# A change to a kernel

A Trainium2 kernel in raw Bass. Each change is traced through the code before it is run; then its result is given, and at the end why.

## The inputs

From the reference program:

~~~python
D_MODEL = 1024
BATCH = 1
SEQ = 1024
DEPTH = 1
GRID_W = 64
CTX_LEN = 256
D_MIX = D_MODEL
D_MLSTM = D_MIX // 2
D_CONV = D_MIX - D_MLSTM
M_HEADS = 4
V_DIM = D_MLSTM // M_HEADS
QK_DIM = V_DIM // 2
D_QK = M_HEADS * QK_DIM
N_GATES = 4 * M_HEADS
CHUNK = 128
CONV_WIDTH = 31
N_EXPERTS = 64
TOP_K = 8
D_EXPERT = D_MODEL // 4
D_SHARED = D_EXPERT
ROUTE_SCALE = 2.5
EXPERT_BLOCK = 128
EPS = 1e-6
IN_SPLITS = (D_QK, 2 * D_QK, 2 * D_QK + D_MLSTM, 2 * D_QK + 2 * D_MLSTM,
             2 * D_QK + 2 * D_MLSTM + N_GATES, 2 * D_QK + 2 * D_MLSTM + N_GATES + D_CONV)
D_IN = 2 * D_QK + 2 * D_MLSTM + N_GATES + 2 * D_CONV
CHUNK_2 = 64
LEFT_CHUNKS = 8
BAND = LEFT_CHUNKS + 1
ATTN_HEADS = 8
HEAD_DIM = 64
D_ATTN = ATTN_HEADS * HEAD_DIM
MAX_REL = 256
REL_FUTURE = CHUNK_2 - 1
N_REL = REL_FUTURE + MAX_REL + 1
D_SSM = D_MODEL // 2
SSM_GROUP = 16
SSM_GROUPS = D_SSM // SSM_GROUP
SSM_STATE = 64
STEP_MIN = 0.001
STEP_MAX = 0.1
N_BRANCH = 2
N_GROUPS = 4
TOP_K_2 = 2
def setup_inputs(seed=0):
    out = dict(first_inputs(seed))
    for name, value in second_inputs(seed + 1).items():
        if name != "x":
            out[name + "_2"] = value
    return out
def setup_inputs(seed=0):
    import zlib
    import numpy as np
    out = dict(_drawn_inputs(seed))
    spreads = {}
    factors = {'conv_ln_b': 2.819,
     'mix_norm_gain_2': 3.657,
     'b_gate_2': 8.0,
     'q_gain_2': 8.0,
     'k_gain_2': 5.985,
     'rel_bias_2': 5.44,
     'ssm_lambda_re_2': 64.0,
     'ssm_log_step_2': 18.887,
     'ssm_b_re_2': 31.728,
     'ssm_b_im_2': 24.624,
     'ssm_c_re_2': 28.848,
     'ssm_c_im_2': 24.952,
     'b_glu_2': 23.275,
     'group_bias_2': 46.705,
     'expert_bias_2': 33.413,
     'ssm_lambda_im_2': 6.289,
     'ffn_norm_gain_2': 4.721}
    for name, (base, spread) in spreads.items():
        noise = np.random.default_rng([zlib.crc32(name.encode()), seed]).standard_normal(out[name].shape)
        drawn = base * np.exp(spread * noise) if base else spread * noise
        out[name] = jnp.asarray(drawn.astype(out[name].dtype))
    for name, factor in factors.items():
        out[name] = (out[name] * factor).astype(out[name].dtype)
    return out
~~~

## The kernel

This version passes the check below. Parts that the changes do not touch are left out, as marked.

~~~python
import math
from contextlib import ExitStack
import concourse.bass as bass
from concourse import mybir
F32 = mybir.dt.float32
F32R = mybir.dt.float32r
I32 = mybir.dt.int32
ACT = mybir.ActivationFunctionType
ALU = mybir.AluOpType
AX_X = mybir.AxisListType.X
P = 128
D = 1024
KD = D // P
T = 1024
NT = T // P
# ... lines 16 to 36 left out
    def __init__(self, nc, name):
        self.sem, self.n = nc.alloc_semaphore(name), 0
    def then(self, ins):
        self.n += 1
        return ins.then_inc(self.sem, 1)
    def wait(self, eng):
        eng.wait_ge(self.sem, self.n)
    def link(self, eng, ins):
        self.then(ins)
        self.wait(eng)
# ... lines 47 to 50 left out
    s.nc, s.A, s.out = nc, A, out
    sb = lambda name, shape, dt=F32: nc.alloc_sbuf_tensor(name, shape, dt)
    s.psum = nc.alloc_psum_tensor("psum", [P, 8 * 512], F32)
    s.bank = [s.psum[:, i * 512:(i + 1) * 512] for i in range(8)]
    s.ident = sb("ident", [P, P])
# ... lines 56 to 58 left out
    s.vec = sb("vec", [P, P])
# ... lines 60 to 68 left out
    with nc.sbuf_tensor("hT_cut", [P, KD, T], F32) as s.hT_cut:
        pass
    s.hT = sb("hT", [P, KD, T])
    s.x_sums = sb("x_sums", [P, NT])
    s.act_c = Chain(nc, "act_own")
    s.dve_c = Chain(nc, "dve_own")
# ... lines 75 to 80 left out
def sem(s, name):
    s.sems.append(s.nc.alloc_semaphore(name))
    return s.sems[-1]
# ... lines 84 to 93 left out
    def __init__(self, s):
        self.s = s
        sb = lambda n: s.mixer.enter_context(s.nc.sbuf_tensor(n, [P, self.ALL], F32))
        self.ss, self.rs = sb("norm_ss"), sb("norm_rs")
        self.landed = [sem(s, f"norm_landed{i}") for i in range(self.ALL)]
        self.summed_a, self.summed_v, self.inverted, self.rooted = (sem(s, f"norm_{x}") for x in ("summed_a", "summed_v", "inverted", "rooted"))
        self.scaled_a, self.scaled_v = sem(s, "norm_scaled_a"), sem(s, "norm_scaled_v")
        self.turned, self.moved_a, self.moved_v = (sem(s, f"norm_{x}") for x in ("turned", "moved_a", "moved_v"))
# ... lines 102 to 119 left out
        tiles = self.part(part)
        return ap[:, tiles.start:tiles.stop]
    def inverse(self, dve, part):
        c, half = self.s.dve_c, self.part(part).stop // 2
# ... lines 124 to 128 left out
    def root(self, act, part):
        act.wait_ge(self.inverted, part + 1)
        act.activation(self.columns(self.rs, part), self.columns(self.ss, part), ACT.Sqrt).then_inc(self.rooted, 1)
# ... lines 132 to 140 left out
        tiles = range(NC) if g == 0 else range(NC + 4 * (g - 1), NC + 4 * g)
# ... lines 142 to 183 left out
    nc, A = s.nc, s.A
# ... lines 185 to 195 left out
        w_src = A["w_ada"][0].rearrange("(k p) (s n) -> s p k n", p=P, n=D)
# ... lines 197 to 302 left out
    def __init__(self, s, at, slots, products, part, gain_row):
        self.s, self.at, self.slots, self.products, self.part, self.gain_row = s, at, slots, products, part, gain_row
        self.product_ready, self.added = sem(s, "ada_product_ready"), sem(s, "ada_added")
        self.ada_in = [sem(s, f"ada_in{i}") for i in range(2)]
        self.rows_in, self.gain_in = sem(s, "ada_rows_in"), [sem(s, f"ada_gain_in{i}") for i in range(2)]
        self.ada_used, self.finished = sem(s, "ada_used"), sem(s, "ada_finished")
    def load(self, pool):
        A, s = self.s.A, self.s
# ... lines 311 to 365 left out
        section, half = 2 + j // 2, j % 2
# ... lines 367 to 382 left out
    last = [entry for i, part in enumerate((("gb", 3, 0), ("ga", 3, 0), ("gb", 3, 1), ("ga", 3, 1))) for entry in (part, ("gate", i, 0))]
# ... lines 384 to 392 left out
def stage_project(s):
    nc, A = s.nc, s.A
    plan = project_plan()
    by_act = ("kt", "gb")
    place = []
# ... lines 398 to 400 left out
        place.append(count[kind in by_act])
    first = {kind: min(i for i, p in enumerate(plan) if p[0] == kind) for kind in ("qk", "v", "kt", "gt", "o", "ga", "gb")}
    last_of = {kind: max(i for i, p in enumerate(plan) if p[0] == kind) for kind in ("qk", "v", "kt", "gt", "o", "ga", "gb")}
    gated = [i for i, entry in enumerate(plan) if entry[0] == "ga"]
    with nc.sbuf_tensor("b_gt", [P, 2, N_GT], F32) as b_gt:
        weights, ring, w_ready = s.mixer_weights, s.mixer_weights.ring, s.mixer_weights.ready
        w_in = A["w_in"][0].rearrange("(k p) n -> p k n", p=P)
# ... lines 408 to 413 left out
        with nc.Block() as block, nc.sbuf_tensor("w_gt", [P, KD, N_GT], F32) as w_gt, \
                nc.sbuf_tensor("ada_part", [P, 2, 512], F32) as part, \
                nc.sbuf_tensor("ada_gain", [P, 2, 512], F32) as gain_row:
# ... lines 417 to 579 left out
    def __init__(self, s):
        self.s = s
        room = s.hcT.rearrange("p k c -> p (k c)")
        self.V = {n: room[:, i * NCOL:(i + 1) * NCOL].rearrange("p (j d h) -> p j d h", j=STEPS, d=2) for i, n in enumerate(self.NAMES)}
        self.ET = room[0:NCOL, 1024:1024 + 3 * P].rearrange("p (c n) -> p c n", c=3)
        self.abs_ready, self.logs_ready, self.lf_ready = (sem(s, f"g_{x}") for x in ("abs_ready", "logs_ready", "lf_ready"))
        self.e_ready, self.e_max, self.scans_ready, self.mt_ready, self.exps_ready = (
            sem(s, f"g_{x}") for x in ("e_ready", "e_max", "scans_ready", "mt_ready", "exps_ready"))
# ... lines 588 to 605 left out
        c.link(act, act.activation(AB, AB, ACT.Exp, scale=-1.0))
# ... lines 607 to 665 left out
    def __init__(self, s):
        self.ring = s.nc.alloc_sbuf_tensor_at("w_ring", [P, 2, KD, 512], F32, offset=self.AT)
        self.w_in = s.A["w_in"][0].rearrange("(k p) n -> p k n", p=P)
        self.ready = {k: sem(s, f"w_{k}_in") for k in ("qk", "v", "gt", "o", "gab0", "gab1")}
    def load(self, sp, slot, c0, name, to=0, n=512):
# ... lines 671 to 700 left out
def stage_mlstm(s):
# ... lines 702 to 716 left out
    with ExitStack() as stack:
# ... lines 718 to 732 left out
        both = lambda first: s.psum[:, first * 512:(first + 2) * 512].rearrange("p (i n) -> p i n", i=2)
        out_banks = lambda v: 2 + 2 * (v % 2)
        with nc.Block() as block:
# ... lines 736 to 821 left out
            def _(act):
                def exps(g):
                    j, d, _ = pairs[P0 + 2 * g]
                    act.wait_ge(masked, g + 1)
                    for h in range(H1):
                        one = decay[:, g % 2, h, :]
# ... lines 828 to 861 left out
            def _(dve):
# ... lines 863 to 883 left out
                def mask(g):
# ... lines 885 to 898 left out
                for p, (j, d, k) in enumerate(pairs):
# ... lines 900 to 904 left out
                    if v >= 0:
# ... lines 906 to 914 left out
                        first = j < (bwd_tile(t) if not d else t + NC)
# ... lines 916 to 943 left out
def stage_mix(s):
    nc = s.nc
    N, NU = 512, NT // 2
    h_inv, h_root, h_ready, turned, moved_v, moved_a = (sem(s, f"x_{x}") for x in ("h_inv", "h_root", "h_ready", "turned", "moved_v", "moved_a"))
    half = lambda u, k: s.bank[4 + 2 * (u % 2) + k // 2][:, (k % 2) * 2 * P:(k % 2 + 1) * 2 * P]
    to_hT = lambda u, k: s.hT[:, k, u * 2 * P:(u + 1) * 2 * P]
    gain = lambda k: s.vec[:, VEC["norm_g"] + k:VEC["norm_g"] + k + 1]
    with nc.Block() as block:
# ... lines 952 to 964 left out
        def _(dve):
            c = s.dve_c
            hs = s.hs[:, :]
            def move(u):
                dve.wait_ge(turned, 2 * u + 1)
                for k in range(2):
                    dve.tensor_scalar(to_hT(u, k), half(u, k), gain(k), None, ALU.mult).then_inc(moved_v, 1)
# ... lines 972 to 995 left out
class OutNorm:
    LAG = 2
    def __init__(self, s, name, stack, src_T, src_low, w_src, x_src, gain, shift, rows_to, keep, router, src_high=None, post=None, bias_src=None, y=None):
        self.s, self.src_T, self.src_low, self.w_src, self.x_src = s, src_T, src_low, w_src, x_src
        self.columns = (gain, shift) if shift else (gain,)
        self.shift, self.rows_to, self.keep, self.router, self.bias_src = shift, rows_to, keep, router, bias_src
        nc = s.nc
        sb = lambda n, shape, dt=F32: stack.enter_context(nc.sbuf_tensor(f"{name}_{n}", shape, dt))
        with nc.sbuf_tensor(f"{name}_w_low", [P, KD, D], F32) as self.w_low:
            pass
        self.w, self.w_high = sb("w", [P, KD, D]), sb("w_high", [P, KD, D])
        self.SLOTS = 4
        self.y = sb("y", [P, self.SLOTS, D]) if y is None else y
        self.src_high = sb("src_high", [P, KD, T]) if src_high is None else src_high
        self.b = sb("b", [P, D]) if bias_src is not None else None
        self.gain_row = sb("gain", [P, D])
        self.shift_row = sb("shift", [P, D]) if shift else None
        self.sq = sb("sq", [P, D], mybir.dt.bfloat16)
        self.ss, self.sums = sb("ss", [P, NT]), sb("sums", [P, NT])
        self.post = None if post is None else s.gpost[:, post, :]
        new = lambda x: sem(s, f"{name}_{x}")
        self.w_in = [new(f"w_in{i}") for i in range(KD // 2)]
        self.b_in, self.x_in, self.w_cut, self.w_ready, self.src_cut = (new(x) for x in ("b_in", "x_in", "w_cut", "w_ready", "src_cut"))
        self.src_ready = [new(f"src_ready_{x}") for x in ("v", "p")]
        self.spread, self.gain_set, self.shift_set = (new(x) for x in ("spread", "gain_set", "shift_set"))
        self.done, self.moved, self.y_summed, self.y_inverted, self.y_rooted, self.y_scaled = (
            new(x) for x in ("done", "moved", "y_summed", "y_inverted", "y_rooted", "y_scaled"))
        self.added = [new(f"added_{x}") for x in ("v", "p")]
        self.x_summed, self.x_inverted, self.x_rooted, self.scaled = (new(x) for x in ("x_summed", "x_inverted", "x_rooted", "scaled"))
        self.normed = [new(f"normed_{x}") for x in ("v", "p")]
        self.turned, self.turned_moved = new("turned"), new("turned_moved")
# ... lines 1027 to 1037 left out
    def wait_x(self, eng, t):
        if self.post is None:
            eng.wait_ge(self.moved, 2 * (t + 1))
        else:
            eng.wait_ge(self.added[t % 2], t // 2 + 1)
    def wait_normed(self, eng, t):
        q = t % 2 if self.shift else 0
        eng.wait_ge(self.normed[q], t // 2 + 1 if self.shift else t + 1)
    def sync(self, sp):
# ... lines 1047 to 1065 left out
        for part in range(3):
            self.wait_kept(sp, part)
        for i in range(self.SLOTS):
            sp.wait_ge(self.stored[i], 16 * len(range(i, NT, self.SLOTS)))
    def store(self, sp, t):
        self.wait_normed(sp, t)
        sp.dma_start(self.rows_to[t * P:(t + 1) * P, :], self.y[:, t % self.SLOTS, :]).then_inc(self.stored[t % self.SLOTS], 16)
    def products(self, pe, i, ks):
        R = self.R
        t, n = divmod(i, 2)
        to = self.s.bank[i % 4]
        rows, cols = slice(t * P, (t + 1) * P), slice(n * 512, (n + 1) * 512)
        for k in ks:
            pe.matmul(to, R(self.src_high[:, k, rows]), R(self.w_high[:, k, cols]), start=(k == 0), stop=False)
            pe.matmul(to, R(self.src_high[:, k, rows]), R(self.w_low[:, k, cols]), start=False, stop=False)
            last = pe.matmul(to, R(self.src_low[:, k, rows]), R(self.w_high[:, k, cols]), start=False, stop=(k == KD - 1))
# ... lines 1082 to 1088 stand in the diff
            pe.wait_ge(self.gain_set, 1)
# ... lines 1090 to 1096 stand in the diff
        pe.wait_ge(self.turned_moved, 2 * (t + 1))
        if t == 0 and self.shift:
            pe.wait_ge(self.shift_set, 1)
        self.router.tensor(pe, t)
    def tensor(self, pe):
        s = self.s
        for r, column in enumerate(self.columns):
            for k in range(KD):
                last = pe.matmul(s.bank[4 + 2 * r + k // 4][:, (k % 4) * P:(k % 4 + 1) * P], column(k).to_broadcast([P, P]), s.ident[:, :],
                                 start=True, stop=True)
            last.then_inc(self.spread, 1)
        for k in range(0, KD, 2):
            pe.wait_ge(self.w_ready, k // 2 + 1)
            for q in range(2):
                pe.wait_ge(self.src_ready[q], k // 2 + 1)
            for i in range(4):
# ... lines 1113 to 1122 stand in the diff
        self.router.tensor_between(pe, 0)
        self.route(pe, NT - self.LAG - 1)
        self.turn(pe, NT - self.LAG)
        self.router.tensor_between(pe, 1)
        self.turn(pe, NT - 1)
        self.route(pe, NT - 2)
        self.route(pe, NT - 1)
        self.router.tensor_behind(pe)
    def scalar(self, act):
        s, R = self.s, self.R
        act.wait_ge(self.spread, len(self.columns))
        if self.shift:
            act.activation(self.whole(self.shift_row[:, :]), self.split(s.psum[:, 3072:4096]), ACT.Copy).then_inc(self.shift_set, 1)
        for k in range(KD):
            act.activation(R(self.src_high[:, k, :]), self.src_T[:, k, :], ACT.Copy).then_inc(self.src_cut, 1)
            if k % 2 == 1:
                act.wait_ge(self.w_in[k // 2], 16)
                act.activation(R(self.w_high[:, k - 1:k + 1, :]), self.w[:, k - 1:k + 1, :], ACT.Copy).then_inc(self.w_cut, 1)
        def sum_y(t):
            act.wait_ge(self.moved, 2 * (t + 1))
            if t >= 1:
                act.wait_ge(self.x_summed, t)
            act.activation(self.sq[:, :], self.y[:, t % self.SLOTS, :], ACT.Square, accum_out=self.ss[:, t:t + 1]).then_inc(self.y_summed, 1)
        def root(sums, inverted, rooted, t):
            act.wait_ge(inverted, t + 1)
            act.activation(sums[:, t:t + 1], sums[:, t:t + 1], ACT.Sqrt).then_inc(rooted, 1)
        def sum_x(t):
            self.wait_x(act, t)
            if self.post is not None:
                act.wait_ge(self.y_summed, t + 1)
            elif t >= 1:
                act.wait_ge(self.x_summed, t)
            act.activation(self.sq[:, :], s.x[:, t, :], ACT.Square, accum_out=self.sums[:, t:t + 1]).then_inc(self.x_summed, 1)
        def move(t):
# ... lines 1157 to 1162 stand in the diff
        for t in range(NT + self.LAG + 2):
            if 2 <= t <= NT:
                root(self.sums, self.x_inverted, self.x_rooted, t - 1)
            if t < NT and self.post is not None:
                sum_y(t)
            if t == 1:
                root(self.sums, self.x_inverted, self.x_rooted, 0)
# ... lines 1170 to 1200 left out
    def take(self, dve, t):
        s = self.s
        for i in (2 * t, 2 * t + 1):
            dve.wait_ge(self.done, i + 1)
            if i % 2 == 0 and t >= self.SLOTS and self.post is not None:
                dve.wait_ge(self.turned, 2 * (t - self.SLOTS + 1))
                dve.wait_ge(self.stored[t % self.SLOTS], 16 * (t // self.SLOTS))
# ... lines 1208 to 1210 left out
            dve.tensor_tensor(to, s.bank[i % 4], other, ALU.add).then_inc(self.moved, 1)
    def inverse(self, dve, sums, summed, inverted, t):
        one = sums[:, t:t + 1]
        dve.wait_ge(summed, t + 1)
        self.s.dve_c.link(dve, dve.tensor_scalar(one, one, 1.0 / D, EPS, ALU.mult, ALU.add))
        dve.reciprocal(one, one).then_inc(inverted, 1)
    def norm(self, dve, t):
# ... lines 1218 to 1224 stand in the diff
        done = dve.scalar_tensor_tensor(self.whole(self.y[:, t % self.SLOTS, :]), self.split(s.x[:, t, :]), self.sums[:, t:t + 1],
                                        self.whole(self.gain_row[:, :]), ALU.mult, ALU.mult)
        if not self.shift:
            done.then_inc(self.normed[0], 1)
            return
        done.then_inc(self.scaled, 1)
        if self.by_dve(t):
            self.add_shift(dve, t)
    def vector(self, dve):
        s, c = self.s, self.s.dve_c
        dve.wait_ge(self.spread, len(self.columns))
        dve.tensor_copy(self.whole(self.gain_row[:, :]), self.split(s.psum[:, 2048:3072])).then_inc(self.gain_set, 1)
        for k in range(0, KD, 2):
            self.src_part(dve, k)
            dve.wait_ge(self.w_cut, k // 2 + 1)
            dve.tensor_tensor(self.R(self.w_low[:, k:k + 2, :]), self.w[:, k:k + 2, :], self.w_high[:, k:k + 2, :], ALU.subtract).then_inc(self.w_ready, 1)
# ... lines 1241 to 1245 left out
        for t in range(NT + self.LAG + 3):
            if t == 1:
                self.take(dve, 1)
            if 1 <= t <= NT:
# ... lines 1250 to 1255 stand in the diff
                self.inverse(dve, self.ss, self.y_summed, self.y_inverted, t)
            if t == 1:
                self.norm(dve, 0)
            if t < NT and self.post is not None:
                dve.wait_ge(self.y_rooted, t + 1)
                y = self.y[:, t % self.SLOTS, :]
# ... lines 1262 to 1266 left out
def stage_out(s, name, router, **parts):
# ... lines 1268 to 1270 left out
        router.out = out
# ... lines 1272 to 1288 left out
class Moe:
    def __init__(self, s, name, E, K, F, direct, acc=None, second=None):
# ... lines 1291 to 1293 left out
        self.rows = nc.dram_tensor(f"{name}_rows", (T, D), F32, kind="Internal").ap()
        self.acc = nc.dram_tensor(f"{name}_acc", (T, D), F32, kind="Internal").ap() if acc is None else acc
# ... lines 1296 to 1302 left out
    RAW, HIGH = 4, 2
# ... lines 1304 to 1307 left out
        self.raw = []
# ... lines 1309 to 1331 left out
        for part in (self.GATE, self.UP):
# ... lines 1333 to 1337 left out
        part = (self.GATE, self.UP, self.DOWN)[i]
# ... lines 1339 to 1342 left out
    def add_slot(self, s, r):
        self.raw.append(self.buffers.enter_context(s.nc.sbuf_tensor(f"{self.name}_raw{r}", [P, 6144], F32)))
    def load_gate_up(self, sp, e, r):
        for part, src in zip((self.GATE, self.UP), self.sources):
# ... lines 1347 to 1353 left out
class FirstWeights:
    TILES = NT // 2
    def __init__(self, s, x_src):
        self.s, self.x_src, self.landed, self.x_landed = s, x_src, [sem(s, f"w2_first_in{h}") for h in range(2)], sem(s, "x2_in")
    def load(self, sp, at):
        s = self.s
        self.raw = s.nc.alloc_sbuf_tensor_at("w2_first", [P, KD, 512], F32, offset=at)
        self.low = s.nc.alloc_sbuf_tensor_at("w2_first_low", [P, KD, 512], F32, offset=at)
        w_src = s.A["w_in_2"][0].rearrange("(k p) n -> p k n", p=P)
        for h in range(2):
            sp.dma_start(self.raw[:, 4 * h:4 * h + 4, :], w_src[:, 4 * h:4 * h + 4, 0:512]).then_inc(self.landed[h], 16)
    def load_x(self, sp):
        for t in range(self.TILES):
            sp.dma_start(self.s.x[:, t, :], self.x_src[t * P:(t + 1) * P, :]).then_inc(self.x_landed, 16)
    def wait(self, sp):
        for h in range(2):
            sp.wait_ge(self.landed[h], 16)
# ... lines 1371 to 1376 stand in the diff
        self.gate, self.mask = (flat[:, i * NT * E:(i + 1) * NT * E].rearrange("p (t e) -> p t e", e=E) for i in range(2))
        self.w_in, self.logits_done, self.scored = sem(s, "r_w_in"), sem(s, "r_logits_done"), sem(s, "r_scored")
        self.shared = Shared(s, mo)
    def hold(self, stack):
        E = self.mo.E
# ... lines 1382 to 1384 left out
        self.biased, self.rest = self.gate, self.mask
        self.top, self.wsum = sb("top", [P, NT, 8]), sb("wsum", [P, NT])
    def load(self, sp):
        A = self.s.A
        sp.dma_start(self.w[:, :, :], A["w_router"][0].rearrange("(p k) e -> p k e", p=P)).then_inc(self.w_in, 16)
        sp.dma_start(self.b[:, :], A["b_router"][0:1, :].to_broadcast([P, self.mo.E])).then_inc(self.w_in, 16)
# ... lines 1391 to 1398 left out
    def tensor_between(self, pe, part):
        if part == 0:
            pe.wait_ge(self.out.moved, 2 * NT)
            pe.wait_ge(self.shared.gu_in, 32)
        self.shared.gate_up(pe, 0, 0, range(part * KD // 2, (part + 1) * KD // 2))
    def tensor_behind(self, pe):
        self.shared.gate_up(pe, 0, 1)
# ... lines 1406 to 1423 left out
    def choose(self, dve, t):
        c = self.s.dve_c
        c.link(dve, dve.tensor_tensor(self.biased[:, t, :], self.score[:, t, :], self.b[:, :], ALU.add))
        c.link(dve, dve.max(self.top[:, t, :], self.biased[:, t, :]))
        c.then(dve.match_replace(out=self.rest[:, t, :], in_to_replace=self.top[:, t, :], in_values=self.biased[:, t, :], imm_value=NEG))
# ... lines 1429 to 1435 left out
    def finish(self, dve):
# ... lines 1437 to 1448 left out
def stage_dispatch(s, mo, gate, mask, start, idx, row_w, side=None):
    nc = s.nc
    E, K, NB, name = mo.E, mo.K, mo.NB, mo.name
    TL, ND = mo.listed, mo.direct
    ROUND = 12582912.0
    TC = 16 // K
    R, CHUNKS = TC * K, ND // TC
    F = lambda ap: ap.bitcast(F32R)
    with ExitStack() as stack:
        sb = lambda n, shape, dt=F32: stack.enter_context(nc.sbuf_tensor(f"{name}_{n}", shape, dt))
        key, blocks, before = sb("key", [P, NT, E]), sb("blocks", [P, E]), sb("before", [P, NT + 1, E])
# ... lines 1460 to 1462 left out
        place, of_block = sb("place", [P, R]), sb("of_block", [P, R])
# ... lines 1464 to 1471 left out
        ranks_done, direct_ready, direct_used, turned, iotas, idx_set, blank, first_out = (
            sem(s, f"{name}_{x}") for x in ("ranks_done", "direct_ready", "direct_used", "tab_turned", "iotas", "idx_set", "blank", "first_out"))
        lists = s.bank[0][:, 0:3 * NB]
        with nc.Block() as block:
# ... lines 1476 to 1548 left out
            def _(dve):
# ... lines 1550 to 1554 left out
                def direct(q):
                    tiles = slice(TL + q * TC, TL + (q + 1) * TC)
# ... lines 1557 to 1642 left out
def stage_experts(s, mo, start, idx, row_w):
# ... lines 1644 to 1647 left out
    with ExitStack() as stack:
# ... lines 1649 to 1651 left out
        raw, RAW = mo.raw, mo.RAW
# ... lines 1653 to 1659 left out
        rows_in, moved, y_free = (sem(s, f"{name}_{n}") for n in ("rows_in", "rows_moved", "y_free"))
        turned, xh_ready, xl_ready = (sem(s, f"{name}_{x}") for x in ("turned", "xh_ready", "xl_ready"))
# ... lines 1662 to 1754 left out
                def turn():
                    for k in range(KD):
                        last = pe.transpose(bx[k // 4][:, (k % 4) * P:(k % 4 + 1) * P], xg[:, k * P:(k + 1) * P], s.ident[:, :])
                        if k % 4 == 3:
                            last.then_inc(turned, 1)
# ... lines 1760 to 1850 left out
                def place(g):
                    dve.wait_ge(rows_in, g + 1)
                    dve.wait_ge(turned, 2 * g)
                    dve.tensor_copy(xg[:, :], landing[:, bass.ds((g & 1) * D, D)]).then_inc(moved, 1)
# ... lines 1855 to 1888 left out
    def __init__(self, s, mo):
        self.s, self.mo = s, mo
        self.ws = s.x[:, 1:5, :].rearrange("p a n -> p (a n)").rearrange("p (i k f) -> p i k f", i=2, k=KD)
        self.wsd = s.x[:, 5:5 + self.KF, :]
        self.gu_in, self.down_in, self.gu_done, self.silu_ready, self.hid_ready, self.down_done, self.moved_a, self.moved_v = (
            sem(s, f"sh_{x}") for x in ("gu_in", "down_in", "gu_done", "silu_ready", "hid_ready", "down_done", "moved_a", "moved_v"))
        self.stored = [sem(s, f"sh_stored{i}") for i in range(self.Y)]
# ... lines 1896 to 1900 left out
        A = self.s.A
# ... lines 1902 to 1954 left out
    def place(self, i):
        t, n = divmod(i, 2)
        return self.y[:, t % self.Y, n * 512:(n + 1) * 512], self.s.bank[6 + i % 2]
    def move_act(self, act, i):
        to, bank = self.place(i)
        act.wait_ge(self.down_done, i + 1)
        act.activation(to, bank, ACT.Copy).then_inc(self.moved_a, 1)
    def move(self, dve, i):
        t = i // 2
        to, bank = self.place(i)
        dve.wait_ge(self.down_done, i + 1)
        dve.wait_ge(self.stored[t % self.Y], 16 * (t // self.Y))
        dve.tensor_copy(to, bank).then_inc(self.moved_v, 1)
def ffn1(s):
    nc, A = s.nc, s.A
    mo = Moe(s, "moe1", E1, TOP1, F1, 4, second=s.second_sum)
    gain, shift = (lambda k: s.mod[:, 3, k, 0:1]), (lambda k: s.mod[:, 2, k, 0:1])
    x_kept = nc.dram_tensor("x1_kept", (T, D), F32, kind="Internal").ap()
    mo.follow = s.first_weights = FirstWeights(s, x_kept)
    router = Router1(s, mo)
    mo.first_rows = router.shared
# ... lines 1976 to 1997 left out
GRP, SG, SP_ = 32, 16, 64
GG = GRP // 2
L2 = 8
NCH = T // L2
NG2, EPG, E2, TOP2, F2 = 4, 4, 16, 2, 256
BIG = 3.0e38
# ... lines 2004 to 2007 left out
    def __init__(self, s, stack):
        self.s = s
        self.ext = s.nc.dram_tensor("rel_ext", (H2, REXT + 1), F32, kind="Internal")
        self.at = here(s)
        self.tile = stack.enter_context(s.nc.sbuf_tensor("bias2", [P, H2, KEYS], F32))
        self.row = stack.enter_context(s.nc.sbuf_tensor("rext", [H2, REXT + 1], F32))
        self.rel_in, self.ext_ready, self.stored, self.loaded = (sem(s, f"b_{x}") for x in ("rel_in", "ext_ready", "stored", "loaded"))
# ... lines 2015 to 2048 left out
        rest = n_v + GG * NCH
# ... lines 2050 to 2058 left out
        self.turn = quarter(0)[:, 256:256 + 2 * levels * GG].rearrange("p (r l g) -> p r l g", r=2, l=levels)
        self.ins, self.b_in, self.c_in, self.inputs_ready = (sem(s, f"s_{x}") for x in ("ins", "b_in", "c_in", "inputs_ready"))
        self.spread, self.lam_turned, self.act_in, self.act_out, self.c_turned = (
            sem(s, f"s_{x}") for x in ("spread", "lam_turned", "act_in", "act_out", "c_turned"))
# ... lines 2063 to 2087 left out
        part = lambda i, g, n: tmp[:, i, 0:g * n].rearrange("p (g n) -> p g n", g=g)
# ... lines 2089 to 2107 left out
        A = self.s.A
# ... lines 2109 to 2160 left out
        for part in TWO_PI:
# ... lines 2162 to 2234 left out
        self.sums = stack.enter_context(nc.sbuf_tensor("entry_sums", [P, 2, NT], F32))
# ... lines 2236 to 2243 left out
        self.x_summed, self.x_inverted, self.x_rooted, self.x_normed = (new(f"x_{x}") for x in ("summed", "inverted", "rooted", "normed"))
# ... lines 2245 to 2247 left out
        self.done, self.copied_v, self.copied_a, self.squared, self.reduced = (new(x) for x in ("done", "copied_v", "copied_a", "squared", "reduced"))
# ... lines 2249 to 2384 left out
        def root(which, t, inverted, rooted):
            act.wait_ge(inverted, t + 1)
            one = sums[:, which, t:t + 1]
            act.activation(one, one, ACT.Sqrt).then_inc(rooted, 1)
        def sum_x(t):
            self.wait_added(act, t)
            if t >= 1:
                act.wait_ge(self.x_summed, t)
            act.activation(self.x_junk, s.x[:, t, :], ACT.Square, accum_out=sums[:, 1, t:t + 1]).then_inc(self.x_summed, 1)
            act.dma_start(self.keep[t * P:(t + 1) * P, :], s.x[:, t, :]).then_inc(self.kept[t], 16)
# ... lines 2395 to 2584 left out
    def __init__(self, s, stack, qT, kT, v_tok, bias, yT):
        self.s, self.qT, self.kT, self.v_tok, self.bias, self.yT = s, qT, kT, v_tok, bias, yT
        sb = lambda name, shape: stack.enter_context(s.nc.sbuf_tensor(name, shape, F32))
        self.lg, self.pr, self.prT = sb("lg", [P, 2, KEYS]), sb("pr", [P, 2, KEYS]), sb("prT", [P, 2, 2, KEYS])
        self.least, self.sums = sb("least", [P, 2]), sb("sums_a", [P, 2, H2])
        self.rsum = sb("rsum", [P, H2])
        self.inv, self.invT = sb("inv", [P, H2, HD]), sb("invT", [P, H2 // 2, P])
        self.scored, self.biased, self.exped, self.attended = (sem(s, f"t_{x}") for x in ("scored", "biased", "exped", "attended"))
        self.turned_a, self.turned_v, self.moved_a, self.moved_v = (sem(s, f"t_{x}") for x in ("turned_a", "turned_v", "moved_a", "moved_v"))
        self.inverted, self.inv_turned, self.inv_moved, self.divided = (sem(s, f"t_{x}") for x in ("inverted", "inv_turned", "inv_moved", "divided"))
# ... lines 2595 to 2781 left out
def stage_ssm(s, t, yT, br):
# ... lines 2783 to 2785 left out
    WT, TM, MG, R, SP, U, UT = (t[n] for n in ("WT", "TM", "MG", "R", "SP", "U", "UT"))
# ... lines 2787 to 2812 left out
    with nc.Block() as block:
# ... lines 2814 to 2908 left out
            def turn(m):
                pe.wait_ge(gelu_ready, 2 * m + 2)
                for j in range(L2):
                    last = pe.transpose(s.bank[m + 4 * (j // 4)][:, (j % 4) * P:(j % 4 + 1) * P], Y[:, j, m * P:(m + 1) * P], s.ident[:, :])
                    if j % 4 == 3:
                        last.then_inc(z_turned, 1)
# ... lines 2915 to 2928 left out
        def _(dve):
# ... lines 2930 to 2934 left out
            one = s.ident[0:SG, 0:SG].rearrange("p (o c) -> p o c", o=1).to_broadcast([SG, GRP, SG])
# ... lines 2936 to 2994 left out
        def _(act):
# ... lines 2996 to 3001 left out
            def move(m):
                act.wait_ge(z_turned, 2 * m + 2)
                act.wait_ge(sp_ready, 2)
                act.activation(zT[:, m, :].rearrange("p (n j) -> p j n", j=L2)[:, 4:8], s.bank[m + 4].rearrange("p (j n) -> p j n", j=4), ACT.Copy).then_inc(z_moved_a, 1)
# ... lines 3006 to 3030 left out
class Branches:
    HALF = T // 2
    def __init__(self, s, yaT, yaT_at, ysT, at):
        nc, A = s.nc, s.A
        self.s, self.y = s, (yaT, ysT)
        self.y_low = (nc.alloc_sbuf_tensor_at("yaT_low", [P, 4, T], F32, offset=yaT_at), s.x_cut[:, 4:8, :])
        self.at = at
        place = lambda name, shape, skip: nc.alloc_sbuf_tensor_at(name, shape, F32, offset=at + skip)
        self.wb, self.wb_low = place("wb_ring", [P, 2, KD, P], 0), place("wb_low", [P, 2, KD, P], 0)
        self.w, self.w_low = (x[:, 0:4, :].rearrange("p a n -> p (a n)").rearrange("p (q k b c) -> p q k b c", q=2, k=KD, b=2)
                              for x in (s.x, s.x_cut))
        self.wb_in, self.w_in = ([sem(s, f"n_{x}{i}") for i in range(2)] for x in ("wb_in", "w_in"))
        self.w_src = A["w_in_2"][0].rearrange("(k p) n -> p k n", p=P)
        self.wb_src = A["w_branch_2"][0].rearrange("(k p) n -> p k n", p=P)
# ... lines 3045 to 3049 left out
def stage_branches(s, br, mT):
# ... lines 3051 to 3053 left out
    with nc.sbuf_tensor("wb_room", [P, 2, KD, P], F32), nc.sbuf_tensor("wb_high", [P, 2, KD, P], F32) as wb_high, \
            nc.sbuf_tensor("h_high", [P, KD, HALF], F32) as h_high, nc.sbuf_tensor("y_high", [P, 2, 4, HALF], F32) as y_high, \
            nc.sbuf_tensor("gw_high", [P, 2, KD, 2, P], F32) as w_high, \
            nc.sbuf_tensor("branch_sig", [P, 2, 2, 512], F32) as sig, nc.sbuf_tensor("branch_tmp", [P, 2, 512], F32) as tmp:
        done, sigged, merged, h_free = (sem(s, f"n_{x}") for x in ("done", "sigged", "merged", "h_free"))
# ... lines 3059 to 3066 left out
        with nc.Block() as block:
# ... lines 3068 to 3108 left out
            def _(act):
# ... lines 3110 to 3134 left out
                def gate(u, b):
# ... lines 3136 to 3157 left out
            def _(dve):
# ... lines 3159 to 3175 left out
                for u in range(UNITS):
# ... lines 3177 to 3184 left out
                    dve.wait_ge(done, 4 * u + 4)
                    dve.wait_ge(sigged, 2 * u + 2)
                    to = mT[:, m, cols(n)]
                    c.then(dve.tensor_tensor(tmp[:, q, :], s.bank[4 * q + 2], sig[:, q, 0, :], ALU.mult))
                    c.link(dve, dve.tensor_tensor(to, s.bank[4 * q + 3], sig[:, q, 1, :], ALU.mult))
# ... lines 3190 to 3198 stand in the diff
        self.pg, self.rest = sb("pg", [P, NT, 16]), sb("rest2", [P, NT, 16])
        self.top, self.find = sb("top2", [P, NT, 8]), sb("find", [P, NT, 8])
        self.gm, self.eg, self.off = (sb(n, [P, NT, NG2]) for n in ("gm", "eg", "off"))
# ... lines 3202 to 3225 stand in the diff
        pass
    def vector(self, dve, t):
        pass
    def last_scalar(self, act):
        act.wait_ge(self.to_exp, 1)
# ... lines 3231 to 3275 stand in the diff
        L(dve.tensor_tensor(sums[:, 2, :], sums[:, 0, :], sums[:, 1, :], ALU.mult))
        L(dve.reciprocal(sums[:, 0, :], sums[:, 2, :]))
        L(dve.tensor_tensor(gate[:, :, :], gate[:, :, :], one(sums[:, 0, :], E2), ALU.mult))
def ffn2(s, merged, yaT, mT, mT_cut, x_kept):
    nc, A = s.nc, s.A
    mo = Moe(s, "moe2", E2, TOP2, F2, NT, acc=s.out[0])
# ... lines 3282 to 3288 stand in the diff
        tab = lambda name, shape, dt: tables.enter_context(nc.sbuf_tensor(name, shape, dt))
        start = tab("start2", [P, mo.E + 1], I32)
        idx = tab("idx2", [P, mo.NB + 5], I32)
        row_w = tab("row_w2", [P, mo.NB + 2], F32)
        mo.hold_weights(s, tables, A["w_e_gate_2"][0], A["w_e_up_2"][0], A["w_e_down_2"][0])
        stage_dispatch(s, mo, gate, mask, start, idx, row_w)
        stage_experts(s, mo, start, idx, row_w)
def block2(s, acc):
    nc, A = s.nc, s.A
    x_kept = nc.dram_tensor("x2_kept", (T, D), F32, kind="Internal").ap()
    with ExitStack() as merged:
        yaT_at = here(s)
        yaT = merged.enter_context(nc.sbuf_tensor("yaT", [P, 4, T], F32))
# ... lines 3302 to 3307 left out
        with nc.sbuf_tensor("mT_cut", [P, KD, T], F32) as mT_cut:
            pass
        mT = merged.enter_context(nc.sbuf_tensor("mT", [P, KD, T], F32))
# ... lines 3311 to 3340 left out
~~~

## The check

Each version is built for the chip and then run in the instruction-level simulator with its race detector on. The run must end, and the outputs must be finite and agree with the reference within bounds. A version can fail by a data race, a semaphore race, a deadlock, NaN or inf, wrong values, a read of memory that it has not written, or a refusal by the build. The simulator fills memory that was never written with NaN and refuses most reads of bytes that still belong to an earlier tile. The race detector takes semaphore waits and drains, with what follows from them, as order. Queue order serves between TensorE's matmuls and transposes, except in the row-tile case below; on another engine it does not order a compute instruction's write after an earlier compute instruction's read, whatever the distance. It also counts as data races, when nothing orders them, two engines on one PSUM bank and 32-partition quadrant, reads included; two matmuls from different row tiles of one tiling mode into one bank and quadrant; and two Pool instructions in which different Q7 cores both read or both write the same 16 partitions, the cores being counted from each operand's start partition. A wait on an engine's compute instruction covers its earlier compute instructions. Most reads of SBUF or PSUM bytes last written under another tensor's name are refused, padding included.

## Change 1, to the kernel above

~~~diff
--- before.py
+++ after.py
@@ -1082,7 +1082,12 @@
         return last
     def turn(self, pe, t):
         s = self.s
-        self.wait_normed(pe, t)
+        if self.router.raw:
+            self.wait_x(pe, t)
+            rows = s.x[:, t, :]
+        else:
+            self.wait_normed(pe, t)
+            rows = self.y[:, t % self.SLOTS, :]
         if t >= 1:
             pe.wait_ge(self.turned_moved, 2 * t)
         else:
@@ -1090,7 +1095,7 @@
             if self.shift:
                 pe.wait_ge(self.shift_set, 1)
         for k in range(KD):
-            last = pe.transpose(s.bank[4 + k // 4][:, (k % 4) * P:(k % 4 + 1) * P], self.y[:, t % self.SLOTS, k * P:(k + 1) * P], s.ident[:, :])
+            last = pe.transpose(s.bank[4 + k // 4][:, (k % 4) * P:(k % 4 + 1) * P], rows[:, k * P:(k + 1) * P], s.ident[:, :])
             if k % 4 == 3:
                 last.then_inc(self.turned, 1)
     def route(self, pe, t):
@@ -1113,10 +1118,30 @@
                 last = self.products(pe, i, (k, k + 1))
                 if k == KD - 2:
                     last.then_inc(self.done, 1)
+        def half(i):
+            pe.wait_ge(self.moved, i - 3)
+            self.products(pe, i, range(KD)).then_inc(self.done, 1)
+        if self.router.raw:
+            for t in range(2, NT):
+                half(2 * t)
+                if t == 2:
+                    self.turn(pe, 0)
+                else:
+                    if t == 3:
+                        self.route(pe, 1)
+                    self.turn(pe, t - 1)
+                half(2 * t + 1)
+                if t == 2:
+                    self.route(pe, 0)
+                    self.turn(pe, 1)
+                else:
+                    self.route(pe, t - 1)
+            self.turn(pe, NT - 1)
+            self.route(pe, NT - 1)
+            return
         for t in range(2, NT):
-            for i in (2 * t, 2 * t + 1):
-                pe.wait_ge(self.moved, i - 3)
-                self.products(pe, i, range(KD)).then_inc(self.done, 1)
+            half(2 * t)
+            half(2 * t + 1)
             if t >= self.LAG + 1:
                 self.route(pe, t - self.LAG - 1)
             self.turn(pe, t - self.LAG)
@@ -1157,6 +1182,19 @@
             for h in range(2):
                 act.wait_ge(self.turned, 2 * t + h + 1)
                 act.activation(s.hT[:, 4 * h:4 * h + 4, t * P:(t + 1) * P], s.bank[4 + h].rearrange("p (k q) -> p k q", k=4), ACT.Copy).then_inc(self.turned_moved, 1)
+        if self.router.raw:
+            sum_x(0)
+            sum_x(1)
+            root(self.sums, self.x_inverted, self.x_rooted, 0)
+            for t in range(2, NT):
+                root(self.sums, self.x_inverted, self.x_rooted, t - 1)
+                if t == 2:
+                    move(0)
+                move(t - 1)
+                sum_x(t)
+            move(NT - 1)
+            root(self.sums, self.x_inverted, self.x_rooted, NT - 1)
+            return
         def move_first(t):
             if 0 <= t - self.LAG < NT:
                 move(t - self.LAG)
@@ -1218,7 +1256,8 @@
         s = self.s
         dve.wait_ge(self.x_rooted, t + 1)
         if self.post is None and t >= self.SLOTS:
-            dve.wait_ge(self.turned, 2 * (t - self.SLOTS + 1))
+            if not self.router.raw:
+                dve.wait_ge(self.turned, 2 * (t - self.SLOTS + 1))
             dve.wait_ge(self.stored[t % self.SLOTS], 16 * (t // self.SLOTS))
         if self.post is not None:
             dve.wait_ge(self.added[t % 2], t // 2 + 1)
@@ -1250,6 +1289,7 @@
                 self.inverse(dve, self.sums, self.x_summed, self.x_inverted, t - 1)
                 if t >= 2:
                     self.norm(dve, t - 1)
+            self.router.before_take(dve, t)
             if t < NT and t != 1:
                 self.take(dve, t)
             if t < NT and self.post is not None:
@@ -1371,6 +1411,9 @@
         sp.wait_ge(self.x_landed, 16 * self.TILES)
 class Router1:
     HALF = NT // 2
+    raw = False
+    def before_take(self, dve, t):
+        pass
     def __init__(self, s, mo):
         self.s, self.mo, E = s, mo, mo.E
         flat = s.x[:, 0, :]
@@ -3190,9 +3233,13 @@
                     dve.tensor_tensor(to, to, tmp[:, q, :], ALU.add).then_inc(merged, 1)
 class Router2:
     NL = NG2 + E2
-    def __init__(self, s, mo, gate, mask):
-        self.s, self.mo, self.gate, self.mask = s, mo, gate, mask
-        self.w_in, self.logits_done, self.to_exp, self.exped = (sem(s, f"q_{x}") for x in ("w_in", "logits_done", "to_exp", "exped"))
+    raw = True
+    BATCHES = {6: (0, 4), 7: (4, 6)}
+    def __init__(self, s, mo, gate, mask, gain):
+        self.s, self.mo, self.gate, self.mask, self.gain = s, mo, gate, mask, gain
+        self.w_in, self.w_scaled, self.logits_done, self.to_exp, self.exped = (
+            sem(s, f"q_{x}") for x in ("w_in", "w_scaled", "logits_done", "to_exp", "exped"))
+        self.first_taken = sem(s, "q_first_taken")
     def hold(self, stack):
         sb = lambda n, shape: stack.enter_context(self.s.nc.sbuf_tensor(n, shape, F32))
         self.w, self.b, self.lg = sb("w_r2", [P, KD, self.NL]), sb("b_r2", [P, self.NL]), sb("l2", [P, NT, self.NL])
@@ -3202,24 +3249,24 @@
         self.el, self.sums = sb("el", [P, NT, E2]), sb("sums2", [P, 3, NT])
     def load(self, sp):
         A, w, b, NL, w_in = self.s.A, self.w, self.b, self.NL, self.w_in
-        sp.dma_start(w[:, :, 0:NG2], A["w_group_router_2"][0].rearrange("(p k) e -> p k e", p=P)).then_inc(w_in, 16)
-        sp.dma_start(w[:, :, NG2:NL], A["w_expert_router_2"][0].rearrange("(p k) e -> p k e", p=P)).then_inc(w_in, 16)
+        sp.dma_start(w[:, :, 0:NG2], A["w_group_router_2"][0].rearrange("(k p) e -> p k e", p=P)).then_inc(w_in, 16)
+        sp.dma_start(w[:, :, NG2:NL], A["w_expert_router_2"][0].rearrange("(k p) e -> p k e", p=P)).then_inc(w_in, 16)
         sp.dma_start(b[:, 0:NG2], A["group_bias_2"].to_broadcast([P, NG2])).then_inc(w_in, 16)
         sp.dma_start(b[:, NG2:NL], A["expert_bias_2"].to_broadcast([P, E2])).then_inc(w_in, 16)
     def load_middle(self, sp, out):
         pass
     def load_later(self, sp, out):
         pass
-    def tensor_between(self, pe, part):
-        pass
-    def tensor_behind(self, pe):
-        pass
+    def place(self, t):
+        return self.s.bank[7 if t in range(*self.BATCHES[7]) else 6][:, t * self.NL:(t + 1) * self.NL]
     def tensor(self, pe, t):
-        s, NL = self.s, self.NL
+        s = self.s
         if t == 0:
-            pe.wait_ge(self.w_in, 64)
+            pe.wait_ge(self.w_scaled, 1)
+        if t == NT - 2:
+            pe.wait_ge(self.first_taken, 1)
         for k in range(KD):
-            last = pe.matmul(s.bank[6][:, t * NL:(t + 1) * NL], s.hT[:, k, t * P:(t + 1) * P], self.w[:, k, :],
+            last = pe.matmul(self.place(t), s.hT[:, k, t * P:(t + 1) * P], self.w[:, k, :],
                              start=(k == 0), stop=(k == KD - 1))
         last.then_inc(self.logits_done, 1)
     def scalar(self, act, t):
@@ -3231,45 +3278,60 @@
         act.activation(self.eg[:, :, :], self.eg[:, :, :], ACT.Exp).then_inc(self.exped, 1)
         act.wait_ge(self.to_exp, 2)
         act.activation(self.gate[:, :, :], self.gate[:, :, :], ACT.Exp).then_inc(self.exped, 1)
-    def finish(self, dve):
-        s, NL, gate, mask = self.s, self.NL, self.gate, self.mask
-        b, lg, pg, rest, top, find, gm, eg, off, el, sums = (self.b, self.lg, self.pg, self.rest, self.top, self.find, self.gm, self.eg,
-                                                             self.off, self.el, self.sums)
-        to_exp, exped = self.to_exp, self.exped
-        one = lambda x, n: x.rearrange("p (t o) -> p t o", o=1).to_broadcast([P, NT, n])
+    def before_take(self, dve, t):
+        if t == 1:
+            dve.wait_ge(self.w_in, 64)
+            dve.tensor_tensor(self.w[:, :, :], self.w[:, :, :], self.gain.rearrange("p (k o) -> p k o", o=1).to_broadcast([P, KD, self.NL]),
+                              ALU.mult).then_inc(self.w_scaled, 1)
+            self.s.dve_c.then(dve.memset(self.pg[:, :, :], -BIG))
+            self.s.dve_c.then(dve.memset(self.find[:, :, :], -BIG))
+        if t in self.BATCHES:
+            self.choose(dve, *self.BATCHES[t], False)
+    def choose(self, dve, first, end, last):
+        s, NL, n = self.s, self.NL, end - first
+        tiles = slice(first, end)
+        lg, pg, rest, top, find, gm, eg, off, el, gate, mask = (
+            x[:, tiles, :] for x in (self.lg, self.pg, self.rest, self.top, self.find, self.gm, self.eg, self.off, self.el, self.gate, self.mask))
         c = s.dve_c
         L = lambda ins: c.link(dve, ins)
-        c.then(dve.memset(pg[:, :, :], -BIG))
-        c.then(dve.memset(find[:, :, :], -BIG))
-        dve.wait_ge(self.w_in, 64)
-        dve.wait_ge(self.logits_done, NT)
-        L(dve.tensor_tensor(lg[:, :, :], s.bank[6][:, 0:NT * NL].rearrange("p (t e) -> p t e", t=NT),
-                            b[:, :].rearrange("p (o e) -> p o e", o=1).to_broadcast([P, NT, NL]), ALU.add))
+        dve.wait_ge(self.logits_done, end)
+        for t in range(first, end):
+            dve.wait_ge(self.out.x_rooted, t + 1)
+            L(dve.scalar_tensor_tensor(self.lg[:, t, :], self.place(t), self.out.sums[:, t:t + 1], self.b[:, :], ALU.mult, ALU.add))
+        if first == 0:
+            dve.sem_inc(self.first_taken, 1)
         L(dve.tensor_copy(pg[:, :, 0:NG2], lg[:, :, 0:NG2]))
-        for t in range(NT):
-            L(dve.max(top[:, t, :], pg[:, t, :]))
+        for t in range(first, end):
+            L(dve.max(self.top[:, t, :], self.pg[:, t, :]))
         L(dve.tensor_copy(find[:, :, 0:1], top[:, :, 0:1]))
-        for t in range(NT):
-            L(dve.match_replace(out=rest[:, t, :], in_to_replace=find[:, t, :], in_values=pg[:, t, :], imm_value=BIG))
-        L(dve.tensor_tensor(gm[:, :, :], rest[:, :, 0:NG2], pg[:, :, 0:NG2], ALU.not_equal))
-        L(dve.tensor_tensor(eg[:, :, :], lg[:, :, 0:NG2], top[:, :, 0:1].to_broadcast([P, NT, NG2]), ALU.subtract))
-        dve.sem_inc(to_exp, 1)
-        L(dve.tensor_scalar(off[:, :, :], gm[:, :, :], -1.0, BIG, ALU.add, ALU.mult))
-        spread = lambda x: x[:, :, :].rearrange("p t (g o) -> p t g o", o=1).to_broadcast([P, NT, NG2, EPG])
-        grouped = el[:, :, :].rearrange("p t (g e) -> p t g e", g=NG2)
+        for t in range(first, end):
+            L(dve.match_replace(out=self.rest[:, t, :], in_to_replace=self.find[:, t, :], in_values=self.pg[:, t, :], imm_value=BIG))
+        L(dve.tensor_tensor(gm, rest[:, :, 0:NG2], pg[:, :, 0:NG2], ALU.not_equal))
+        L(dve.tensor_tensor(eg, lg[:, :, 0:NG2], top[:, :, 0:1].to_broadcast([P, n, NG2]), ALU.subtract))
+        if last:
+            dve.sem_inc(self.to_exp, 1)
+        L(dve.tensor_scalar(off, gm, -1.0, BIG, ALU.add, ALU.mult))
+        spread = lambda x: x.rearrange("p t (g o) -> p t g o", o=1).to_broadcast([P, n, NG2, EPG])
+        grouped = el.rearrange("p t (g e) -> p t g e", g=NG2)
         L(dve.tensor_tensor(grouped, lg[:, :, NG2:NL].rearrange("p t (g e) -> p t g e", g=NG2), spread(gm), ALU.mult))
         L(dve.tensor_tensor(grouped, grouped, spread(off), ALU.add))
-        for t in range(NT):
-            L(dve.max(top[:, t, :], el[:, t, :]))
+        for t in range(first, end):
+            L(dve.max(self.top[:, t, :], self.el[:, t, :]))
         L(dve.tensor_copy(find[:, :, 0:TOP2], top[:, :, 0:TOP2]))
-        for t in range(NT):
-            L(dve.match_replace(out=rest[:, t, :], in_to_replace=find[:, t, :], in_values=el[:, t, :], imm_value=BIG))
-        L(dve.tensor_tensor(mask[:, :, :], rest[:, :, :], el[:, :, :], ALU.not_equal))
-        L(dve.tensor_tensor(mask[:, :, :].rearrange("p t (g e) -> p (t g) e", g=NG2), mask[:, :, :].rearrange("p t (g e) -> p (t g) e", g=NG2),
-                            gm[:, :, :].rearrange("p t (g o) -> p (t g) o", o=1).to_broadcast([P, NT * NG2, EPG]), ALU.mult))
-        L(dve.tensor_tensor(gate[:, :, :], el[:, :, :], top[:, :, 0:1].to_broadcast([P, NT, E2]), ALU.subtract))
-        dve.sem_inc(to_exp, 1)
-        dve.wait_ge(exped, 2)
+        for t in range(first, end):
+            L(dve.match_replace(out=self.rest[:, t, :], in_to_replace=self.find[:, t, :], in_values=self.el[:, t, :], imm_value=BIG))
+        L(dve.tensor_tensor(mask, rest, el, ALU.not_equal))
+        L(dve.tensor_tensor(mask.rearrange("p t (g e) -> p (t g) e", g=NG2), mask.rearrange("p t (g e) -> p (t g) e", g=NG2),
+                            gm.rearrange("p t (g o) -> p (t g) o", o=1).to_broadcast([P, n * NG2, EPG]), ALU.mult))
+        L(dve.tensor_tensor(gate, el, top[:, :, 0:1].to_broadcast([P, n, E2]), ALU.subtract))
+        if last:
+            dve.sem_inc(self.to_exp, 1)
+    def finish(self, dve):
+        s, gate, mask, eg, sums = self.s, self.gate, self.mask, self.eg, self.sums
+        one = lambda x, n: x.rearrange("p (t o) -> p t o", o=1).to_broadcast([P, NT, n])
+        L = lambda ins: s.dve_c.link(dve, ins)
+        self.choose(dve, NT - 2, NT, True)
+        dve.wait_ge(self.exped, 2)
         L(dve.tensor_tensor(gate[:, :, :], gate[:, :, :], mask[:, :, :], ALU.mult))
         L(dve.tensor_reduce(sums[:, 0, :], gate[:, :, :], AX_X, ALU.add))
         L(dve.tensor_reduce(sums[:, 1, :], eg[:, :, :], AX_X, ALU.add))
@@ -3282,7 +3344,7 @@
     v = VEC["ffn_norm_gain_2"]
     gain = lambda k: s.vec[:, v + k:v + k + 1]
     gate, mask = (s.gpost[:, 0, i * NT * E2:(i + 1) * NT * E2].rearrange("p (t e) -> p t e", t=NT) for i in range(2))
-    stage_out(s, "out_2", Router2(s, mo, gate, mask), src_T=mT, src_low=mT_cut, w_src=A["w_out_2"][0], x_src=x_kept, src_high=s.hT_cut,
+    stage_out(s, "out_2", Router2(s, mo, gate, mask, s.vec[:, v:v + KD]), src_T=mT, src_low=mT_cut, w_src=A["w_out_2"][0], x_src=x_kept, src_high=s.hT_cut,
               gain=gain, shift=None, rows_to=mo.rows, keep=mo.acc, y=yaT)
     merged.close()
     with ExitStack() as tables:
~~~

### Trace

1. Hunks in order.
 - `turn`: for `router.raw` the PE waits `wait_x` and transposes `s.x[:, t, :]` instead of the `y` slot, into banks 4 and 5.
 - `tensor`: adds `half(i)` and a raw schedule with lag 1.
 - `scalar`: adds a raw ACT schedule that returns early.
 - `norm`: drops the `turned` wait for raw.
 - `vector`: calls `before_take` ahead of `take`. Router1 gets `raw = False` and a no-op.
 - Router2: new semaphores `w_scaled` and `first_taken`, weights loaded as `(k p)`, gain folded into `w`, logits in banks 6 and 7, and `choose` per batch (0,4), (4,6), (6,8).
 - `ffn2`: passes `s.vec[:, v:v + KD]`.

2. Does the layout match? Raw rows go in as `rows[:, k * P:(k + 1) * P]`, so `hT[p, k]` holds feature k·128+p. The weights now use `(k p) e -> p k e`, the same feature. The gain column `s.vec[:, v + k]` is transposed by `spread` into columns k·128+p, so it has this layout too. The old `(p k)` weights went with the permuted `y`, written through `whole`/`split`; raw x bypasses that permutation. The operands agree.

3. Is the algebra the same? The old logits were sum(x·r·g·w)+b. The new ones scale `w` by g once, then `scalar_tensor_tensor(..., place(t), sums[:, t:t+1], b, mult, add)` applies r and the bias. `inverse` forms 1/(mean+eps) and ACT takes its root, so `sums` holds r once `x_rooted` has counted t+1, and `choose` waits for exactly that. One input is in PSUM and the others in SBUF, which suits VectorE. Only rounding changes.

4. PE order by hand. Tiles 0 and 1 leave `done` at 4.
 - t=2: half(4) (moved≥1), turn(0) (moved≥2, gain_set), half(5) (moved≥2), route(0), turn(1) (moved≥4, turned_moved≥2).
 - t=3: half(6), route(1), turn(2) (moved≥6), half(7) (moved≥4), route(2).
 - t=4: half(8), turn(3) (moved≥8), half(9), route(3).
 - t=7: half(14), turn(6) (moved≥14), half(15), route(6). Then turn(7), route(7).
 Each turn and route from 0 to 7 occurs once.

5. ACT order: sum_x(0), sum_x(1), root(0). At t=2: root(1), move(0), move(1), sum_x(2). At t=3: root(2), move(2), sum_x(3). At t=7: root(6), move(6), sum_x(7). Then move(7), root(7).
 DVE order: take 0; take 1, inverse(0), weight scaling, norm(0); inverse(1), norm(1), take 2; and so on. At t=6: inverse(5), norm(5), choose(0,4), take 6. At t=7: inverse(6), norm(6), choose(4,6), take 7. Last come inverse(7), norm(7), choose(6,8).

6. Is there a cycle at the start? inverse(1) needs sum_x(1), which needs moved 4, reached by take 1. root(1) then frees norm(1). take 2 needs done 6, from half(5), which sits behind turn(0) and its moved 2. route(0) needs turned_moved 2 from move(0), which follows root(1); DVE reaches inverse(1) without any route. It also needs `w_scaled`, issued at DVE t=1. No cycle.

7. Middle trip: choose(0,4) waits logits_done 4 with moved at 12. route(3) needs turned_moved 8, so move(3), and half(9) needs moved 6. Neither needs take 6. choose(4,6) needs route(5), behind turn(5) (moved 12), half(13) (moved 10) and move(5), all met before take 7. route(6) waits `first_taken`, raised by choose(0,4), before DVE needs logits_done 8. turn(6) needs moved 14, from take 6, whose done 14 is half(13), earlier on PE. turn(7) needs moved 16, and half(15) precedes it. No cycle.

8. Can DVE and PE meet on one bank? The Trainium skill's page on PSUM makes bank × quadrant the unit, even for disjoint columns. choose(0,4) reads bank 6. PE may then run routes 4 and 5, and `place` puts those in bank 7. Route 6 returns to bank 6 but waits `first_taken`. That `sem_inc` is a sequencer action, yet the last read was issued through `L`, whose `c.wait` holds DVE until completion. choose(4,6) reads bank 7 while route 6 may write bank 6. choose(6,8) waits logits_done 8. Separated on every schedule.

9. Banks 4 and 5: turn(t) waits turned_moved 2t, so move(t-1) has read both. turn(0) keeps the `gain_set` wait, which covers DVE's copy. Banks 0 to 3: half(i) keeps moved≥i-3, the read of half i-4.

10. `src_high=s.hT_cut` shares its place with `hT`. Can move(t) overwrite source columns still in use at lag 1? turn(t) waits moved 2(t+1), which follows done 2t+2, so tile t's products have finished; move(t) waits that turn. Later products read only their own tile's columns, still under the `hT_cut` name. Each route reads columns that move wrote under `hT`. Closed.

11. `s.x[:, t, :]`: for `post` None, `wait_x` is moved≥2(t+1), the same guard that `sum_x` uses before squaring this row. The printed code writes no row after its take. With PE no longer reading `y`, the reuse hazard in `norm(4)` is only the store of tile 0, and the `stored[t % 4]` wait remains. The dropped `turned` wait guarded nothing else.

12. Batch buffers: `pg` and `find` are memset whole at t=1 by `c.then`; the first `L` in choose waits the full count of `dve_c`, covering both. Columns 4 to 15 of `pg` stay at -BIG. Each batch touches only its own tiles. Slices such as `gm` with t and g adjacent keep `(t g)` a single step, and broadcasts use n = 4, 2, 2. `to_exp` rises only in the last batch, after earlier `eg` and `gate` slices were linked, so ACT's whole-array Exp sees finished data, and DVE writes neither array until `exped` reaches 2.

13. Weight scaling waits `w_in` 64 and writes in place; PE waits `w_scaled`. The position of `router.load` in `sync` is left out. A load behind the first store would block norm(0), but the printed lines do not show that.

14. Does the early return in `scalar` skip `last_scalar`? Its call site is left out (either the rest of `scalar` or `stage_out`). Were it inside `scalar`, `finish` would hang on `exped` 2. The printed lines do not settle this; it is the main remaining risk. The early return in `tensor` skips only `tensor_between` and `tensor_behind`, which were empty for Router2.

15. Weighing: the printed lines show no fault. The riskiest new access is the DVE read of bank 6 during later routing, closed by `if t == NT - 2: pe.wait_ge(self.first_taken, 1)` together with `place` sending tiles 4 and 5 to bank 7. The remaining doubt is a hang through an unseen call site. The forecast is that the version passes.

Verdict before the run: it passes the check (chance of passing: 83 in 100).

### Result

The version passed the check. It also gave the right result on a Trainium2 chip.

## Why change 1 passed

A near version failed with a data race:

~~~text
PsumBankConflict: PSUM bank conflict (core 0): DVE READ(psum) and the earlier PE WRITE(psum) both use PSUM bank 6, partitions 0-31, and nothing orders them: the earlier instruction is PE instruction #9259 and engine DVE is only synchronized with PE instructions through #9251.
Prior Instruction I-15133 :  PE Matmult out=[dt.float32@psum_set+3152:[[4096, 128], [1, 20]]] in=[dt.float32@w_r2_set+140:[[160, 128], [1, 20]], dt.float32@hT_set+7680:[[8192, 128], [1, 128]]] start_tensor_calc=False stop_tensor_calc=True tile_size=(128, 128) tile_position=(0, 0)  update:S[q_logits_done]++1
[cut]
~~~

From that version to this one:

~~~diff
--- before.py
+++ after.py
@@ -3240,4 +3240,5 @@
         self.w_in, self.w_scaled, self.logits_done, self.to_exp, self.exped = (
             sem(s, f"q_{x}") for x in ("w_in", "w_scaled", "logits_done", "to_exp", "exped"))
+        self.first_taken = sem(s, "q_first_taken")
     def hold(self, stack):
         sb = lambda n, shape: stack.enter_context(self.s.nc.sbuf_tensor(n, shape, F32))
@@ -3257,10 +3258,14 @@
     def load_later(self, sp, out):
         pass
+    def place(self, t):
+        return self.s.bank[7 if t in range(*self.BATCHES[7]) else 6][:, t * self.NL:(t + 1) * self.NL]
     def tensor(self, pe, t):
-        s, NL = self.s, self.NL
+        s = self.s
         if t == 0:
             pe.wait_ge(self.w_scaled, 1)
+        if t == NT - 2:
+            pe.wait_ge(self.first_taken, 1)
         for k in range(KD):
-            last = pe.matmul(s.bank[6][:, t * NL:(t + 1) * NL], s.hT[:, k, t * P:(t + 1) * P], self.w[:, k, :],
+            last = pe.matmul(self.place(t), s.hT[:, k, t * P:(t + 1) * P], self.w[:, k, :],
                              start=(k == 0), stop=(k == KD - 1))
         last.then_inc(self.logits_done, 1)
@@ -3293,5 +3298,7 @@
         for t in range(first, end):
             dve.wait_ge(self.out.x_rooted, t + 1)
-            L(dve.scalar_tensor_tensor(self.lg[:, t, :], s.bank[6][:, t * NL:(t + 1) * NL], self.out.sums[:, t:t + 1], self.b[:, :], ALU.mult, ALU.add))
+            L(dve.scalar_tensor_tensor(self.lg[:, t, :], self.place(t), self.out.sums[:, t:t + 1], self.b[:, :], ALU.mult, ALU.add))
+        if first == 0:
+            dve.sem_inc(self.first_taken, 1)
         L(dve.tensor_copy(pg[:, :, 0:NG2], lg[:, :, 0:NG2]))
         for t in range(first, end):
~~~

The riskiest place is VectorE reading logits while TensorE is still routing. `choose(0,4)` waits for `logits_done` 4, but by then PE may be writing the logits of tile 4.

Here `place` sends tiles 4 and 5 to `bank[7]`. Tiles 6 and 7 return to bank 6, but `pe.wait_ge(self.first_taken, 1)` at `t == NT - 2` holds them. `dve.sem_inc(self.first_taken, 1)` follows reads issued through `L`, whose wait covers their completion. `choose(4,6)` reads bank 7 while tile 6 may write bank 6, and `choose(6,8)` waits for all eight.

The near version kept every tile in bank 6. Its message names a PE write at psum+3152. Bank 6 starts at 3072, and the difference of 80 is 4·20, so this is tile 4. The input `hT_set+7680` is 7·1024+512, which is k=7 of tile 4. DVE was synchronized only through PE #9251, eight before #9259. The printed part of the message does not name the DVE instruction, but `choose(4,6)` and `choose(6,8)` first wait for `logits_done` 6 and 8, which would cover #9259, so the read is one of `choose(0,4)`.

The deciding rule is that two engines on one PSUM bank and 32-partition quadrant need an order, even at disjoint columns. The message shows it, and the Trainium skill's PSUM page states it as a hardware error.

The trace in hindsight. Step 8 decided it, naming both the bank split and `first_taken`; the near version's message confirms that risk.

Step 12 is false in "DVE writes neither array until exped reaches 2": the last batch writes `gate` for tiles 6 and 7 after the first `to_exp` increment. The gate Exp is safe because it waits for `to_exp` 2.

Step 14 is false in "skips only `tensor_between` and `tensor_behind`": the return also skips the old loop and the closing `turn` and `route` calls, which the raw schedule replaces.

Steps 13 and 14 left the router load's position and the `last_scalar` call site open; the pass settles that neither hangs. Step 11 on rows of `s.x`, and step 2 on `whole`/`split`, rested partly on left-out lines.

To carry over. When a consumer on another engine starts reading PSUM batch by batch while TensorE still produces later results, check that the next writes go to another bank or 32-partition quadrant, or wait for a signal raised after the reads complete; disjoint columns of one bank and quadrant are not enough.
